# A change to a kernel

A Trainium2 kernel in raw Bass. Each change is traced through the code before it is run; then its result is given, and at the end why.

## The inputs

From the reference program:

~~~python
D_MODEL = 1024
BATCH = 1
SEQ = 512
DEPTH = 2
N_MIXERS = 2
N_RWKV = (DEPTH + N_MIXERS - 1) // N_MIXERS
N_MLA = DEPTH // N_MIXERS
NORM_EPS = 1e-6
RWKV_HEAD = 64
RWKV_HEADS = D_MODEL // RWKV_HEAD
DECAY_LORA = 64
ICLR_LORA = 64
VRES_LORA = 32
GATE_LORA = 160
GN_EPS = 64e-5
MLA_HEADS = 16
QK_NOPE = 64
QK_ROPE = 32
V_HEAD = 64
Q_LORA = 384
KV_LORA = 256
ROPE_THETA = 10000.0
Q_BLOCK = 128
N_EXPERTS = 16
EXPERT_FF = 1024
EC_CAPACITY = 2
kernel_name = 'hybrid_rwkv7_mla_ecmoe_encoder'
~~~

The reference program's inputs, by name, type and shape:

~~~text
x: float32 [1, 512, 1024]
positions: int32 [1, 512]
norm_mix_g: float32 [2, 1024]
norm_ffn_g: float32 [2, 1024]
rw_mu: float32 [1, 6, 1024]
rw_wr: float32 [1, 1024, 1024]
rw_wk: float32 [1, 1024, 1024]
rw_wv: float32 [1, 1024, 1024]
rw_wo: float32 [1, 1024, 1024]
rw_w0: float32 [1, 2, 1024]
rw_w1: float32 [1, 2, 1024, 64]
rw_w2: float32 [1, 2, 64, 1024]
rw_a0: float32 [1, 2, 1024]
rw_a1: float32 [1, 2, 1024, 64]
rw_a2: float32 [1, 2, 64, 1024]
rw_g1: float32 [1, 1024, 160]
rw_g2: float32 [1, 160, 1024]
rw_kk: float32 [1, 1024]
rw_ka: float32 [1, 1024]
rw_rk: float32 [1, 16, 64]
rw_gn_g: float32 [1, 1024]
rw_gn_b: float32 [1, 1024]
rw_v0: float32 [0, 1024]
rw_v1: float32 [0, 1024, 32]
rw_v2: float32 [0, 32, 1024]
mla_w_in: float32 [1, 1024, 672]
mla_q_norm_g: float32 [1, 384]
mla_kv_norm_g: float32 [1, 256]
mla_w_uq: float32 [1, 384, 1536]
mla_w_ukv: float32 [1, 256, 2048]
mla_q_head_g: float32 [1, 96]
mla_k_head_g: float32 [1, 96]
mla_w_o: float32 [1, 1024, 1024]
moe_router: float32 [2, 1024, 16]
moe_w_gate: float32 [2, 16, 1024, 1024]
moe_w_up: float32 [2, 16, 1024, 1024]
moe_w_down: float32 [2, 16, 1024, 1024]
~~~

## The kernel

This version passes the check below. Parts that the changes do not touch are left out, as marked.

~~~python
from contextlib import ExitStack
import numpy as np
import concourse.bass as bass
from concourse import mybir
F32 = mybir.dt.float32
I32 = mybir.dt.int32
ALU = mybir.AluOpType
ACT = mybir.ActivationFunctionType
AX = mybir.AxisListType.X
P = 128
D = 1024
S = 512
NT = S // P
# ... lines 14 to 19 left out
NPAIR = D // (2 * HEAD)
DECAY = -float(np.exp(-0.5))
CH = 64
NCH = S // CH
LOADS = 6 * 16
LEVELS = 5
# ... lines 26 to 36 left out
NB = 8
# ... lines 38 to 41 left out
class Jobs:
    def __init__(self, order):
        self.at, self.count = {}, [0] * NB
        for name, bank in order:
            self.count[bank] += 1
            self.at[name] = (bank, self.count[bank])
    def __getitem__(self, name):
        return self.at[name]
def trunk(nc, a):
    with ExitStack() as ctx:
        sem = lambda name: ctx.enter_context(nc.semaphore(name))
        sb = lambda name, shape, dt=F32: ctx.enter_context(nc.sbuf_tensor(name, shape, dt))
# ... lines 54 to 63 left out
        def place(start):
            at = [start]
            def take(*shape):
                n = int(np.prod(shape))
                v = arena[:, at[0]:at[0] + n]
                at[0] += n
                assert at[0] <= ARENA, at[0]
                if len(shape) > 1:
                    names = "abcde"[:len(shape)]
                    v = v.rearrange(f"p ({' '.join(names)}) -> p {' '.join(names)}",
                                    **{c: s for c, s in zip(names, shape)})
# ... lines 75 to 81 stand in the diff
        common = place(0)
        x_sb = common(NT, D)
        h_tok = common(NT, D)
        hT = common(ND, S)
        AFTER_H = common.at[0]
        pre = place(AFTER_H)
        gain_row = pre(D)
        vec_rows = pre(P)
        w1_sb = pre(ND, 2 * LORA)
# ... lines 91 to 102 left out
        strict_incl = [body(2, CH) for _ in range(2)]
        lower4 = body(2, CH)
        level_mask = body(LEVELS, CH)
        eye = body(CH)
# ... lines 107 to 112 left out
        AR = [[body(2, NCH, CH) for _ in range(2)] for _ in range(2)]
        AQ = [body(2, NT, 2, CH) for _ in range(2)]
        LRB = [body(2, NT, 3, CH) for _ in range(2)]
        MRK = [body(2, NT, 2, CH) for _ in range(2)]
# ... lines 117 to 119 left out
        blocks = [[body(2, NT, CH) for _ in range(2)] for _ in range(LEVELS)]
        Um = [body(2, NT, CH) for _ in range(2)]
        inverse_at = body.at[0]
        Tm = body(2, 2, NT * CH)
        Xm = [body(2 * NT, CH) for _ in range(2)]
        over = place(inverse_at)
        PQ = [over(2, NT, 2, CH) for _ in range(2)]
        assert over.at[0] <= body.at[0]
        over = place(blocks_at)
        ZM = [over(2, NT, 2, CH) for _ in range(2)]
        states = over(2, NCH, CH)
        assert over.at[0] <= blocks_at + LEVELS * 2 * S
# ... lines 132 to 151 left out
        yT = hT
# ... lines 153 to 208 left out
        full = [sem(f"bank_full{b}") for b in range(NB)]
        free = [sem(f"bank_free{b}") for b in range(NB)]
# ... lines 211 to 274 left out
        ld_pair = sem("ld_pair")
# ... lines 276 to 310 left out
        def open_job(pe, jobs, name):
            b, n = jobs[name]
            if n > 1:
                pe.wait_ge(free[b], n - 1)
            return ps[b]
        def job_full(eng, jobs, name):
            b, n = jobs[name]
            eng.wait_ge(full[b], n)
            return ps[b]
        def job_read(eng, jobs, name):
            b, n = jobs[name]
            eng.wait_ge(free[b], n)
# ... lines 323 to 325 left out
        def norm_act(act, x_loaded):
# ... lines 327 to 331 left out
            for k in range(0, ND, 2):
                b = job_full(act, norm_jobs, k)
                nc.scalar.copy(hT[:, k, :], b[:, :]).then_inc(free[norm_jobs[k][0]], 1)
# ... lines 335 to 364 left out
        def pre_pe(pe):
            pe.wait_ge(ld_vec, 16 * 8)
            nc.tensor.transpose(ps[0][:, 0:V_N * ND], vec_rows[0:V_N * ND, :],
                                ident[0:V_N * ND, 0:V_N * ND]).then_inc(full[0], 1)
            pe.wait_ge(ld_lora, 16 * 6)
            for n, (name, w, m) in enumerate([("w", w1_sb, P), ("a", a1_sb, P), ("ga", g1_sb, P), ("gb", g1_sb, GATE - P)]):
                src = xmix[min(n, 2)]
                pe.wait_ge(mix_ready, ND * (min(n, 2) + 1))
                b = open_job(pe, pre_jobs, name)
# ... lines 374 to 385 left out
        def pre_dve(dve):
            job_full(dve, pre_jobs, "cols")
            nc.vector.tensor_copy(cols, ps[0][:, 0:V_N * ND])
            nc.vector.tensor_tensor(shift[:, :, 1:S - 1], hT[:, :, 0:S - 2], hT[:, :, 2:S], ALU.add)
# ... lines 390 to 395 left out
            for n, (row, buf) in enumerate(MIX):
                if n >= 3:
                    dve.wait_ge(full[pre_jobs[("w", "a", "gb")[n - 3]][0]], 1)
                for k in range(ND):
                    nc.vector.scalar_tensor_tensor(xmix[buf][:, k, :], shift[:, k, :],
                                                   cols[:, (V_MU + row) * ND + k:(V_MU + row) * ND + k + 1],
                                                   hT[:, k, :], ALU.mult, ALU.add).then_inc(mix_ready, 1)
            dve.wait_ge(gate_ready, 2)
            nc.vector.tensor_scalar(gate_a, gate_a, 0.5, 0.5, ALU.mult, ALU.add)
            nc.vector.tensor_scalar(gate_b[0:GATE - P, :], gate_b[0:GATE - P, :], 0.5, 0.5, ALU.mult, ALU.add)
# ... lines 406 to 418 left out
        half = [slice(n * CH, (n + 1) * CH) for n in range(2)]
        def masks_dve(dve):
# ... lines 421 to 426 left out
            nc.vector.memset(in_chunk.rearrange("p (c j) -> p c j", j=CH)[:, :, 0:1], 0.0)
# ... lines 428 to 431 left out
            xor64 = cx[:, 2 * P:2 * P + CH]
            for q in half:
# ... lines 434 to 437 left out
            nc.vector.tensor_scalar(eye, xor64, 1.0, None, ALU.is_lt)
            nc.vector.tensor_scalar(level_mask[:, 0, :], xor64, 4.0, None, ALU.is_lt)
            dve.drain()
            for d in range(2):
                nc.vector.tensor_tensor(lower4[:, d, :], strict_incl[1 - d][:, 0, :], level_mask[:, 0, :], ALU.mult)
            for n in range(1, LEVELS):
                nc.vector.tensor_scalar(cx[:, P:P + CH], xor64, float(2 ** (n + 2)), None, ALU.is_lt)
                dve.drain()
                nc.vector.scalar_tensor_tensor(level_mask[:, n, :], xor64, float(2 ** (n + 1)), cx[:, P:P + CH],
# ... lines 447 to 455 stand in the diff
                names = [f"w{piece[1]}", f"a{piece[1]}"]
            return [((x, u), PREP_BANK[x]) for x in names or []]
        order = []
        for u in range(NPAIR):
            order += [(("LR", 0, h, u), 2 + h) for h in range(2)] + [(("L", h, u), 6 + h) for h in range(2)]
            order += [(("LR", 1, h, u), 4 + h) for h in range(2)]
            order += [(("bonus", u), 6), (("vt", u), 7), (("at0", u), 0), (("bt0", u), 1)]
            order += [(("MR", 0, h, u), 2 + h) for h in range(2)]
            order += [(("kt0", u), 6), (("at1", u), 7), (("bt1", u), 0), (("kt1", u), 1)]
            order += [(("MR", 1, h, u), 4 + h) for h in range(2)]
# ... lines 466 to 484 stand in the diff
            alone += prep_jobs(piece, 0)
        pj = Jobs(alone + [(("v", 0), 6)])
        def bc(v, *shape):
            return v.to_broadcast(list(shape))
        flat = lambda v: v.rearrange("p m j -> p (m j)")
        chunks = lambda v: v.rearrange("p (c j) -> p c j", j=CH)
        by_head = lambda v: v.rearrange("p (m h j) -> p m h j", m=NT, h=2)
        token = lambda c: slice(c * CH, (c + 1) * CH)
        def proj_piece(pe, jb, name, u, k):
            n = {"r": 0, "k": 1, "v": 2}[name]
            b = open_job(pe, jb, (name, u)) if k == 0 else ps[jb[(name, u)][0]]
            last = nc.tensor.matmul(b[:, :], w_sl[:, n, k, :], xmix[n][:, k, :], start=(k == 0), stop=(k == ND - 1))
            if k == ND - 1:
                last.then_inc(full[jb[(name, u)][0]], 1)
        def prep_pe(pe, piece, jb, u):
            if piece[0] in ("r", "k"):
                for k in range(ND):
                    proj_piece(pe, jb, piece[0], u, k)
            if piece[0] == "kn":
                b = open_job(pe, jb, ("kn", u))
                pe.wait_ge(ksq_ready, u + 1)
                nc.tensor.matmul(b[:, :], head_ones, kraw, start=True, stop=True).then_inc(full[jb[("kn", u)][0]], 1)
            if piece[0] == "wa":
                d = piece[1]
                for kind, w, src, q in (("w", w2_sl, lora_w, half[d]), ("a", a2_sl, lora_a, half[1 - d])):
                    b = open_job(pe, jb, (f"{kind}{d}", u))
                    nc.tensor.matmul(b[:, :], w[q, :], src[q, :], start=True, stop=True).then_inc(full[jb[(f"{kind}{d}", u)][0]], 1)
        def prep_act(act, piece, jb, u):
            if piece[0] == "r":
                b = job_full(act, jb, ("r", u))
                nc.scalar.copy(rT, b[:, :]).then_inc(free[jb[("r", u)][0]], 1)
            if piece[0] == "k":
# ... lines 517 to 519 left out
                nc.scalar.copy(kT, b[:, :]).then_inc(free[jb[("k", u)][0]], 1)
# ... lines 521 to 523 left out
            if piece[0] == "wa":
# ... lines 525 to 532 left out
            if piece[0] == "cum":
                act.wait_ge(cum_ready, 2 * u + piece[1] + 1)
                if piece[1] == 0:
                    job_full(act, jb, ("kn", u))
# ... lines 537 to 540 left out
        def prep_cols(dve, pair):
            nc.vector.tensor_copy(pc.unsqueeze(2), cols.rearrange("p (g q) -> p g q", q=ND)[:, :, bass.ds(pair, 1)])
# ... lines 543 to 545 left out
        def prep_dve(dve, piece, jb, u, par):
            d = piece[1] if len(piece) > 1 else 0
            if piece[0] == "kn":
                job_read(dve, jb, ("k", u))
                nc.vector.tensor_scalar(kkn, kT, pc[:, V_KK:V_KK + 1], None, ALU.mult)
                b = job_full(dve, jb, ("kn", u))
                nc.vector.tensor_scalar(rk_cols, b[:, :], 1e-24, None, ALU.max).then_inc(knorm_clamped, 1)
                dve.drain().then_inc(free[jb[("kn", u)][0]], 1)
# ... lines 554 to 559 left out
            if piece[0] == "cum":
                job_read(dve, jb, (f"w{d}", u))
                nc.vector.tensor_scalar(tw, tw, 0.5 * DECAY, 0.5 * DECAY, ALU.mult, ALU.add)
                dve.drain()
                if d == 0:
                    nc.vector.tensor_tensor_scan(cs, in_chunk, tw, 0.0, ALU.mult, ALU.add)
                else:
                    nc.vector.tensor_tensor_scan(cs[:, ::-1], in_chunk, tw[:, ::-1], 0.0, ALU.mult, ALU.add)
                dve.drain()
                nc.vector.tensor_tensor(cx, cs, tw, ALU.subtract).then_inc(cum_ready, 1)
            if piece[0] == "rate":
                job_read(dve, jb, (f"a{d}", u))
                nc.vector.tensor_scalar(ta, ta, 0.5, 0.5, ALU.mult, ALU.add)
                dve.drain()
                nc.vector.tensor_scalar(tw, ta, -1.0, pc[:, V_KA:V_KA + 1], ALU.add, ALU.mult)
                nc.vector.tensor_tensor(ta, ta, kkn, ALU.mult)
                dve.drain()
                nc.vector.scalar_tensor_tensor(tw, tw, 1.0, kT, ALU.add, ALU.mult)
                dve.drain()
            if piece[0] == "ops" and 0 in piece[2]:
                dve.wait_ge(exps_ready, 2 * u + d + 1)
                job_read(dve, jb, ("r", u))
                nc.vector.tensor_tensor(AR[par][d][:, 1, :, :], chunks(rT), chunks(cs), ALU.mult)
                nc.vector.scalar_tensor_tensor(AR[par][d][:, 0, :, :], chunks(kkn), -1.0, chunks(cx), ALU.mult, ALU.mult)
# ... lines 584 to 586 left out
            if piece[0] == "ops" and 2 in piece[2]:
                if d == 0:
                    nc.vector.tensor_copy(rk_cols, tw)
                else:
                    nc.vector.tensor_tensor(rk_cols, rk_cols, tw, ALU.add)
                end = chunks(cs)[:, :, CH - 1:CH] if d == 0 else chunks(cs)[:, :, 0:1]
                nc.vector.tensor_copy(end_dec[par][:, d, :].unsqueeze(2), end)
# ... lines 594 to 597 left out
        def first_pe(pe):
            pe.wait_ge(ld_pair, LOADS)
            for piece in ALONE:
                prep_pe(pe, piece, pj, 0)
            for k in range(ND):
                proj_piece(pe, pj, "v", 0, k)
        def first_act(act):
# ... lines 605 to 607 left out
            nc.scalar.copy(vT, b[:, :])
# ... lines 609 to 612 left out
        def turn(pe, name, src):
            b = open_job(pe, rj, name)
            for m in range(NT):
                last = nc.tensor.transpose(b[:, m * P:(m + 1) * P], src(m), ident[:, :])
            last.then_inc(full[rj[name][0]], 1)
        def across(pe, kind, st, d, u):
            bs = [open_job(pe, rj, (kind, d, h, u)) for h in range(2)]
            for m in range(NT):
                for p in range(2):
                    c = 2 * m + p
                    last = [nc.tensor.matmul(bs[h][half[p], m * P:(m + 1) * P], st[half[h], token(c)],
                                             AR[u % 2][d][half[h], :, c, :], start=True, stop=True)
# ... lines 625 to 630 stand in the diff
                for m in range(NT):
                    for p in range(2):
                        o = (h * NT + m) * w
                        last = nc.tensor.matmul(b[half[p], o:o + w], st(half[p], h, m), mv(half[p], h, m), start=True, stop=True)
            last.then_inc(full[rj[name][0]], 1)
        def pairs_pe(pe):
            for u in range(NPAIR):
                more = u < NPAIR - 1
                if u:
                    pe.wait_ge(operands_ready, 2 * u)
                across(pe, "LR", Bt[0], 0, u)
                bs = [open_job(pe, rj, ("L", h, u)) for h in range(2)]
                for d in range(2):
                    for m in range(NT):
                        for p in range(2):
                            c = 2 * m + p
                            o = (d * NT + m) * CH
                            last = [nc.tensor.matmul(bs[h][half[p], o:o + CH], AR[u % 2][d][half[h], 0, c, :], Bt[d][half[h], token(c)],
# ... lines 649 to 652 left out
                b = open_job(pe, rj, ("bonus", u))
                nc.tensor.matmul(b[:, :], head_ones, rk_cols, start=True, stop=True).then_inc(full[rj[("bonus", u)][0]], 1)
                if u:
                    job_read(pe, rj, ("v", u - 1))
                plain = lambda v: (lambda m: v[:, m * P:(m + 1) * P])
                part_a = lambda d: plain(AR[u % 2][d][:, 0, :, :].rearrange("p c j -> p (c j)"))
                turn(pe, ("vt", u), plain(vT))
                turn(pe, ("at0", u), part_a(0))
                turn(pe, ("bt0", u), plain(Bt[0]))
                across(pe, "MR", Kt[0], 0, u)
                turn(pe, ("kt0", u), plain(Kt[0]))
                turn(pe, ("at1", u), part_a(1))
# ... lines 665 to 684 stand in the diff
                        prep_pe(pe, ("kn",), rj, u)
                        for k in range(4):
                            proj_piece(pe, rj, "r", u, k)
                    if lv == 2:
                        if u:
                            pe.wait_ge(ynorm_ready, u)
                            turn(pe, ("yT", u), plain(ysq))
                        for d in range(2):
                            job_read(pe, rj, ("vt", u))
# ... lines 694 to 701 stand in the diff
                            pe.wait_ge(blocks_ready, 12 * u + 2 * d + 2)
                        else:
# ... lines 704 to 720 stand in the diff
                    job_read(pe, rj, (f"at{d}", u))
                    bs = [open_job(pe, rj, ("PQ", d, h, u)) for h in range(2)]
                    for h in range(2):
                        for m in range(NT):
                            for q in half:
                                last = nc.tensor.matmul(bs[h][q, m * P:(m + 1) * P], Um[d][q, h, m, :],
                                                        AQ[d][q, h, m, :, :].rearrange("p a b -> p (a b)"), start=True, stop=True)
                        last.then_inc(full[rj[("PQ", d, h, u)][0]], 1)
                for d in range(2):
                    job_read(pe, rj, (f"kt{d}", u))
                    job_read(pe, rj, (f"bt{d}", u))
                    open_job(pe, rj, ("N", d, u))
                for m in range(NT):
                    for d in range(2):
                        for h in range(2):
                            last = nc.tensor.matmul(ps[4 + d][half[h], token(2 * m + d)], ktok[d][half[d], m, half[h]], vtok[half[d], m, half[h]],
                                                    start=(m == 0), stop=False, skip_group_check=True)
                last.then_inc(keys_added, 1)
                if more:
                    proj_piece(pe, rj, "v", u, 2)
                pe.wait_ge(keys_added, u + 1)
                for m in range(NT):
                    for d in range(2):
                        for h in range(2):
                            p = 1 - d
                            nc.tensor.matmul(ps[4 + d][half[h], token(2 * m + p)], ktok[d][half[p], m, half[h]], vtok[half[p], m, half[h]],
                                             start=False, stop=False, skip_group_check=True)
                for d in range(2):
                    for h in range(2):
                        job_read(pe, rj, ("PQ", d, h, u))
                    bs = [open_job(pe, rj, ("ZM", d, p, u)) for p in range(2)]
                    for m in range(NT):
                        for h in range(2):
                            last = [nc.tensor.matmul(bs[p][half[h], m * P:(m + 1) * P], PQ[d][half[p], h, m, 0, :],
                                                     LRB[d][half[p], h, m, 1:3, :].rearrange("p a b -> p (a b)"), start=True, stop=True)
# ... lines 756 to 758 left out
                for m in range(NT):
                    for d in range(2):
                        for h in range(2):
                            p = 1 - d
                            last = nc.tensor.matmul(ps[4 + d][half[h], token(2 * m + p)], LRB[d][half[p], h, m, 2, :], PQ[d][half[p], h, m, 1, :],
                                                    start=False, stop=False, skip_group_check=True)
                last.then_inc(corrections_added, 1)
                if more:
                    proj_piece(pe, rj, "v", u, 3)
                pe.wait_ge(corrections_added, u + 1)
                for m in range(NT):
                    for d in range(2):
                        for h in range(2):
                            last = nc.tensor.matmul(ps[4 + d][half[h], token(2 * m + d)], LRB[d][half[d], h, m, 2, :], PQ[d][half[d], h, m, 1, :],
# ... lines 773 to 775 left out
                for d in range(2):
                    for p in range(2):
                        job_read(pe, rj, ("ZM", d, p, u))
                ys = [open_job(pe, rj, ("y", h, u)) for h in range(2)]
                def out_part(mv, st, first):
                    for h in range(2):
                        for m in range(NT):
                            for q in half:
                                last = nc.tensor.matmul(ys[h][q, token(m)], st(q, h, m), mv(q, h, m), start=(first and m == 0),
                                                        stop=False, skip_group_check=True)
                    return last
                def out_state(n):
                    for h in range(2):
                        for d, c in ((0, n), (1, NCH - 1 - n)):
                            last = nc.tensor.matmul(ys[h][half[c % 2], token(c // 2)], ZM[d][half[h], c % 2, c // 2, 0, :],
                                                    states[half[h], d, n, :], start=False, stop=(n == NCH - 1), skip_group_check=True)
                        if n == NCH - 1:
                            last.then_inc(full[rj[("y", h, u)][0]], 1)
                for n in range(1, NCH):
                    for d in range(2):
                        pe.wait_ge(state_ready[d], (NCH - 1) * u + n)
                        c = (n, NCH - 1 - n)[d]
                        if n < NCH - 1:
                            for h in range(2):
                                last = nc.tensor.matmul(ps[4 + d][half[h], token(c)], ZM[d][half[h], c % 2, c // 2, 1, :], states[half[h], d, n, :],
                                                        start=False, stop=(n == NCH - 2), skip_group_check=True)
                            last.then_inc(chain_ready[d] if n < NCH - 2 else full[rj[("N", d, u)][0]], 1)
                    if n <= 2:
                        d = n - 1
                        out_part(lambda q, h, m: vtok[q, m, half[h]], lambda q, h, m: MRK[d][q, h, m, 1, :], n == 1)
                    if n == 3:
# ... lines 807 to 810 left out
                        b = open_job(pe, rj, ("g", u))
# ... lines 812 to 819 left out
                    if 3 <= n < NCH - 1 and more:
                        proj_piece(pe, rj, "v", u, n + 1)
        def last_y_pe(pe):
            pe.wait_ge(ynorm_ready, 1)
            for t in range(NT):
                last = nc.tensor.transpose(ps[0][:, t * P:(t + 1) * P], ysq[:, t * P:(t + 1) * P], ident[:, :])
# ... lines 826 to 829 left out
        def y_feature(act, bank, n, pair):
            act.wait_ge(full[bank], n)
            nc.scalar.activation(ytok_flat, ps[bank][:, :], ACT.Identity, bias=cols[:, bass.ds(pair + V_GNB * ND, 1)],
                                 scale=cols[:, bass.ds(pair + V_GNG * ND, 1)]).then_inc(free[bank], 1)
# ... lines 834 to 836 left out
        def pairs_act(act):
            for u in range(NPAIR):
                more = u < NPAIR - 1
                def turned(name, dst):
                    b = job_full(act, rj, (name, u))
                    nc.scalar.copy(dst, b[:, :] if len(dst.shape) == 2 else by_head(b[:, :])).then_inc(free[rj[(name, u)][0]], 1)
# ... lines 843 to 849 left out
                turned("kt1", flat(ktok[1]))
                if u:
                    y_square(act, u)
                for lv in range(LEVELS):
                    if lv == 0 and more:
                        prep_act(act, ("wa", 0), rj, u)
                    if lv == 2:
                        if u:
                            y_feature(act, *rj[("yT", u)], u - 1)
                        for d in range(2):
                            b = job_full(act, rj, ("x0", d, u))
# ... lines 861 to 870 stand in the diff
                        prep_act(act, ("kkn",), rj, u)
                        prep_act(act, ("cum", 0), rj, u)
                        prep_act(act, ("r",), rj, u)
                    if lv == 3 and more:
                        prep_act(act, ("wa", 1), rj, u)
                for h in range(2):
                    b = job_full(act, rj, ("PQ", 0, h, u))
                    nc.scalar.copy(PQ[0][:, h].rearrange("p m a j -> p (m a j)"), b[:, :]).then_inc(free[rj[("PQ", 0, h, u)][0]], 1)
                if more:
                    prep_act(act, ("cum", 1), rj, u)
                for n in range(NCH - 1):
# ... lines 882 to 886 left out
                    last = nc.scalar.activation(states[:, 1, n + 1, :], ps[rj[("N", 1, u)][0]][:, token(c)], ACT.Identity,
                                                scale=end_dec[u % 2][:, 1, c:c + 1])
                    last.then_inc(state_ready[1], 1)
                    if n == 4:
# ... lines 891 to 893 left out
                        nc.scalar.copy(gT, b[:, :]).then_inc(free[rj[("g", u)][0]], 1)
                act.drain().then_inc(free[rj[("N", 1, u)][0]], 1)
                if more:
                    b = job_full(act, rj, ("v", u))
                    job_read(act, rj, ("bonus", u))
                    nc.scalar.copy(vT, b[:, :]).then_inc(free[rj[("v", u)][0]], 1)
                for h in range(2):
                    b = job_full(act, rj, ("y", h, u))
                    nc.scalar.copy(ytok[:, :, h, :], b[:, 0:256].rearrange("p (t v) -> p t v", t=NT)).then_inc(free[rj[("y", h, u)][0]], 1)
        def y_rstd(pool, n):
            pool.wait_ge(yvar_ready, n)
            nc.gpsimd.tensor_scalar(stat2, stat2, 1.0 / HEAD, GN_EPS, ALU.mult, ALU.add)
            pool.drain()
            nc.gpsimd.tensor_tensor(rstd8, stat2, mhalf[:, 0:8], ALU.pow).then_inc(yrstd_ready, 1)
        def pairs_pool(pool):
            for u in range(NPAIR):
                def take_blocks(lv, d):
                    nc.gpsimd.tensor_tensor(blocks[lv][d].rearrange("p h m j -> p (h m) j"), LRB[d].rearrange("p h m a j -> p (h m) a j")[:, :, 0, :],
                                            bc(level_mask[:, lv, :].unsqueeze(1), P, 2 * NT, CH), ALU.mult).then_inc(blocks_ready, 1)
                for d in range(2):
                    for h in range(2):
                        job_read(pool, rj, ("LR", d, h, u))
                    take_blocks(0, d)
                    pool.drain()
                    nc.gpsimd.tensor_tensor(Um[d].rearrange("p h m j -> p (h m) j"), blocks[0][d].rearrange("p h m j -> p (h m) j"),
                                            bc(eye.unsqueeze(1), P, 2 * NT, CH), ALU.add).then_inc(blocks_ready, 1)
                for lv in range(1, LEVELS):
# ... lines 921 to 925 left out
        def y_centre(dve):
            nc.vector.tensor_reduce(stat, y3, AX, ALU.add)
# ... lines 928 to 930 left out
            nc.vector.tensor_tensor(y3, y3, bc(stat.unsqueeze(2), P, 8, HEAD), ALU.subtract).then_inc(ycen_ready, 1)
        def y_variance(dve, n):
            dve.wait_ge(ysq_ready, n)
            nc.vector.tensor_reduce(stat2, ysq.rearrange("p (g v) -> p g v", v=HEAD), AX, ALU.add).then_inc(yvar_ready, 1)
        def y_scale(dve, n):
            dve.wait_ge(yrstd_ready, n)
            nc.vector.tensor_tensor(ysq.rearrange("p (g v) -> p g v", v=HEAD), y3, bc(rstd8.unsqueeze(2), P, 8, HEAD), ALU.mult).then_inc(ynorm_ready, 1)
        def y_finish(dve, bank, n, parity, dst):
            dve.wait_ge(free[bank], n)
            nc.vector.tensor_tensor(ytok_flat, ytok_flat, bonus[parity], ALU.add)
            dve.drain()
            nc.vector.tensor_tensor(dst, ytok_flat, gT, ALU.mult).then_inc(ydone_ready, 1)
        def last_y_dve(dve):
# ... lines 944 to 946 left out
            y_finish(dve, 0, 1, 1, yT[:, NPAIR - 1, :])
        def pairs_dve(dve):
            for u in range(NPAIR):
                more = u < NPAIR - 1
                def masked(kind, d, dst):
                    for h in range(2):
                        name = (kind, d, h, u)
                        b = job_full(dve, rj, name)
                        nc.vector.tensor_tensor(dst[:, h, :, 0:2, :].rearrange("p m a j -> p m (a j)"), b[:, :].rearrange("p (m x) -> p m x", m=NT),
                                                bc(strict_incl[d].rearrange("p a j -> p (a j)").unsqueeze(1), P, NT, P), ALU.mult).then_inc(free[rj[name][0]], 1)
                if more:
                    prep_cols(dve, u + 1)
                masked("LR", 0, LRB[0])
                for h in range(2):
                    name = ("L", h, u)
                    b = job_full(dve, rj, name)
                    nc.vector.tensor_tensor(Tm[:, h].rearrange("p d (m j) -> p d m j", j=CH), b[:, :].rearrange("p (d m j) -> p d m j", d=2, j=CH),
                                            bc(lower4.unsqueeze(2), P, 2, NT, CH), ALU.mult).then_inc(free[rj[name][0]], 1)
                masked("LR", 1, LRB[1])
                b = job_full(dve, rj, ("bonus", u))
                nc.vector.tensor_tensor(bonus[u % 2], b[:, :], vT, ALU.mult).then_inc(free[rj[("bonus", u)][0]], 1)
                masked("MR", 0, MRK[0])
                if u:
                    for h in range(2):
                        job_read(dve, rj, ("y", h, u - 1))
                    y_centre(dve)
                masked("MR", 1, MRK[1])
# ... lines 974 to 981 stand in the diff
                        prep_dve(dve, ("cum", 0), rj, u, (u + 1) % 2)
                    if lv == 1 and u:
                        y_scale(dve, u)
                    if lv == 1 and more:
                        prep_dve(dve, ("kn",), rj, u, (u + 1) % 2)
                    if lv == 2 and more:
                        prep_dve(dve, ("kkn",), rj, u, (u + 1) % 2)
                        prep_dve(dve, ("rate", 0), rj, u, (u + 1) % 2)
                    if lv == 3 and more:
                        prep_dve(dve, ("ops", 0, (0, 1, 2)), rj, u, (u + 1) % 2)
                    if lv == 3 and u:
                        y_finish(dve, *rj[("yT", u)], (u - 1) % 2, y_out[u % 2])
                    if lv == 4 and more:
# ... lines 995 to 999 left out
                for d in range(2):
                    for p in range(2):
                        name = ("ZM", d, p, u)
                        b = job_full(dve, rj, name)[:, :].rearrange("p (m a j) -> p m a j", m=NT, a=2)
                        nc.vector.tensor_tensor(ZM[d][:, p, :, 1, :], b[:, :, 1, :], bc(eye.unsqueeze(1), P, NT, CH), ALU.add)
                        nc.vector.tensor_tensor(ZM[d][:, p, :, 0, :], b[:, :, 0, :],
                                                AR[u % 2][d][:, 1, :, :].rearrange("p (m z) j -> p m z j", z=2)[:, :, p, :], ALU.add).then_inc(free[rj[name][0]], 1)
                for n in range(NCH - 1):
# ... lines 1008 to 1011 left out
                    nc.vector.tensor_scalar(states[:, 0, n + 1, :], ps[rj[("N", 0, u)][0]][:, token(n)], end_dec[u % 2][:, 0, n:n + 1], None,
                                            ALU.mult).then_inc(state_ready[0], 1)
                    if n in (1, 3, 5) and more:
                        prep_dve(dve, ("ops", 1, (n // 2,)), rj, u, (u + 1) % 2)
                dve.drain().then_inc(free[rj[("N", 0, u)][0]], 1)
        def pair_loads(sp, pair):
            c = bass.ds(pair * P, P)
            for n, w in enumerate(("rw_wr", "rw_wk", "rw_wv")):
                sp.dma_start(w_sl[:, n], a[w][0].rearrange("(k p) n -> p k n", p=P)[:, :, c]).then_inc(ld_pair, 16)
            sp.dma_start(w2_sl, a["rw_w2"][0].rearrange("e k n -> (e k) n")[:, c]).then_inc(ld_pair, 16)
            for e in range(2):
                sp.dma_start(a2_sl[half[1 - e], :], a["rw_a2"][0, e][:, c]).then_inc(ld_pair, 16)
# ... lines 1024 to 1027 left out
        oj = Jobs([((t, z), (2 * t + z) % NB) for t in range(NT) for z in range(2)])
        def out_pe(pe, n):
# ... lines 1030 to 1032 left out
            for t in range(NT):
                for z in range(2):
                    b = open_job(pe, oj, (t, z))
                    for k in range(ND):
                        last = nc.tensor.matmul(b[:, :], yT[:, k, t * P:(t + 1) * P], wo_sb[:, k, z * 512:(z + 1) * 512],
                                                start=(k == 0), stop=(k == ND - 1))
                    last.then_inc(full[oj[(t, z)][0]], 1)
        def out_dve(dve, n):
            if n == 0:
                dve.wait_ge(ld_x2, 16 * NT)
            for t in range(NT):
                for z in range(2):
                    b = job_full(dve, oj, (t, z))
                    xs = x_sb[:, t, z * 512:(z + 1) * 512]
                    nc.vector.tensor_tensor(xs, xs, b[:, :], ALU.add).then_inc(free[oj[(t, z)][0]], 1)
# ... lines 1048 to 1059 left out
        route_jobs = Jobs([("lg", 0), ("at", 1), ("st", 2)])
        def route_pe(pe, layer):
            pe.wait_ge(ld_router[layer], 32)
            for t in range(NT):
                for k in range(ND):
                    last = nc.tensor.matmul(ps[0][:, t * NE:(t + 1) * NE], hT[:, k, t * P:(t + 1) * P], router_sb[:, k, :],
# ... lines 1066 to 1083 left out
        def route_dve(dve):
# ... lines 1085 to 1088 left out
            nc.vector.tensor_tensor(logit, lg, rmax.unsqueeze(2).to_broadcast([P, NT, NE]), ALU.subtract).then_inc(logit_ready, 1)
# ... lines 1090 to 1094 left out
            nc.vector.tensor_tensor(aff[:, :, 0:NE], logit, rmax.unsqueeze(2).to_broadcast([P, NT, NE]), ALU.mult).then_inc(aff_ready, 1)
# ... lines 1096 to 1109 left out
            nc.vector.tensor_scalar(cumT[0:NE, :], cumT[0:NE, :], -1.0, None, ALU.add).then_inc(slot_ready, 1)
# ... lines 1111 to 1150 left out
        def moe_pe(pe, it, layer, more):
            def chunk_into(bank, c, st):
# ... lines 1153 to 1158 left out
                last.then_inc(full[bank] if c % 2 else chunk_used[layer], 1)
# ... lines 1160 to 1198 left out
        def moe_act(act, it):
            for z in range(2):
                filled(act, z, it, 0)
                nc.scalar.copy(xeT[:, 4 * z:4 * z + 4, :].rearrange("p k s -> p (k s)"), ps[z][:, :]).then_inc(free[z], 1)
            def half_tanh(e):
# ... lines 1204 to 1206 left out
                nc.scalar.activation(th, ps[3][:, :], ACT.Tanh, scale=0.5).then_inc(tanh_ready, 1)
            def hidden(e):
                filled(act, 7, it, e + 1)
                nc.scalar.copy(hidT[e].rearrange("p (z k) s -> p k z s", z=2),
                               ps[7][:, :].rearrange("p (k z s) -> p k z s", k=4, z=2)).then_inc(free[7], 1)
# ... lines 1212 to 1222 left out
        def moe_dve(dve, it, more):
            filled(dve, 2, it, 0)
            nc.vector.tensor_copy(combT, ps[2][:, :]).then_inc(free[2], 1)
            for e in range(2):
                dve.wait_ge(tanh_ready, it * 2 + (e + 1))
                nc.vector.scalar_tensor_tensor(th, th, 1.0, ps[3][:, :], ALU.add, ALU.mult).then_inc(free[3], 1)
                dve.drain()
                filled(dve, 4, it, e + 1)
                nc.vector.scalar_tensor_tensor(hid[e].rearrange("p (k q) -> p q k", k=4), th.rearrange("p (q k) -> p q k", k=4), 0.5,
                                               ps[4][:, :].rearrange("p (q k) -> p q k", k=4), ALU.mult, ALU.mult).then_inc(free[4], 1)
# ... lines 1233 to 1237 left out
            for j, (b, n) in enumerate(comb_at):
                t, z = divmod(j, 2)
                filled(dve, b, it, n)
                xs = x_sb[:, t, z * 512:(z + 1) * 512]
                nc.vector.tensor_tensor(xs, xs, ps[b][:, :], ALU.add).then_inc(free[b], 1)
# ... lines 1243 to 1288 left out
        def mla_in_act(act):
            for t, z in CB:
                w = 512 if z == 0 else QL + KVL + ROPE - 512
                b = job_full(act, mj, (t, z))
                nc.scalar.copy(c_tok[:, t, z * 512:z * 512 + w], b[:, 0:w]).then_inc(free[mj[(t, z)][0]], 1)
# ... lines 1294 to 1317 left out
        def mla_in_dve(dve):
# ... lines 1319 to 1339 left out
            nc.vector.tensor_scalar(ang, ang, -1.0, float(np.pi / 2), ALU.mult, ALU.add).then_inc(red_ready, 1)
# ... lines 1341 to 1389 left out
        def keys_act(act, jobs, u, v):
            if u > 0:
                act.wait_ge(full[jobs[("Tk", u - 1, 1)][0]], jobs[("Tk", u - 1, 1)][1])
            for z in range(2):
# ... lines 1394 to 1397 left out
                nc.scalar.copy(v[:, 2 * z:2 * z + 2, :, :].rearrange("p t h v -> p (t h) v"), kv[:, :, NOPE:]).then_inc(free[jobs[("kv", u, z)][0]], 1)
        def queries_act(act, jobs, u):
            if u > 0:
                act.wait_ge(full[jobs[("Tq", u - 1, 1)][0]], jobs[("Tq", u - 1, 1)][1])
            for z in range(2):
                b = job_full(act, jobs, ("q", u, z))
                nc.scalar.activation(q_sq[:, 4 * z:4 * z + 4, :].rearrange("p g c -> p (g c)"), b[:, 0:4 * QK], ACT.Square).then_inc(qksq_ready, 1)
                nc.scalar.copy(q_tok[:, 4 * z:4 * z + 4, :].rearrange("p g c -> p (g c)"), b[:, 0:4 * QK]).then_inc(free[jobs[("q", u, z)][0]], 1)
# ... lines 1406 to 1411 left out
        def keys_sum_dve(dve, u):
# ... lines 1413 to 1415 left out
            nc.vector.tensor_tensor(kss.rearrange("p (t h) -> p t h", h=2), kss.rearrange("p (t h) -> p t h", h=2),
                                    krope_ss.unsqueeze(2).to_broadcast([P, NT, 2]), ALU.add).then_inc(qkss_ready, 1)
# ... lines 1418 to 1437 left out
        def queries_dve(dve, jobs, u):
            dve.wait_ge(qksq_ready, 2 * u + 2)
            nc.vector.tensor_reduce(qss, q_sq, AX, ALU.add).then_inc(qkss_ready, 1)
# ... lines 1441 to 1512 left out
        def attn_act(act, it):
            for u in range(2):
# ... lines 1515 to 1527 left out
                for h in range(2):
                    for t in (0, 2):
                        b = job_full(act, aj, ("PT", u, h, t))
                        nc.scalar.copy(probT[h][:, t, :], b[:, :]).then_inc(free[aj[("PT", u, h, t)][0]], 1)
# ... lines 1532 to 1534 left out
                nc.scalar.copy(hT[:, bass.ds(it * 2 + u, 1), :].rearrange("p a s -> p (a s)"), b[:, :]).then_inc(free[aj[("o", u)][0]], 1)
# ... lines 1536 to 1725 left out
        def _(sp):
            load_x(sp, ld_x)
            load_gain(sp, 0)
            for dst, w, swap in ((w1_sb, "rw_w1", 0), (a1_sb, "rw_a1", 1)):
                for e in range(2):
                    sp.dma_start(dst[:, :, half[e ^ swap]], a[w][0, e].rearrange("(k p) n -> p k n", p=P)).then_inc(ld_lora, 16)
# ... lines 1732 to 1757 left out
            sp.wait_ge(ld_pair, LOADS * NPAIR)
            sp.wait_ge(ld_gate, 16 * 2 * NPAIR)
            sp.dma_start(yT[:, 0:NPAIR - 1, :], y_dram[0:NPAIR - 1].rearrange("k p s -> p k s")).then_inc(ld_y, 16)
# ... lines 1761 to 1813 left out
~~~

## The check

Each version is built for the chip and then run in the instruction-level simulator with its race detector on. The run must end, and the outputs must be finite and agree with the reference within bounds. A version can fail by a data race, a semaphore race, a deadlock, NaN or inf, wrong values, a read of memory that it has not written, or a refusal by the build. The simulator fills memory that was never written with NaN and refuses most reads of bytes that still belong to an earlier tile.

## Change 1, to the kernel above

~~~diff
--- before.py
+++ after.py
@@ -75,7 +75,9 @@
                 return v
             take.at = at
             return take
-        ps = [ctx.enter_context(nc.psum_tensor(f"bank{b}", [P, 512], F32)) for b in range(NB)]
+        banks06 = ctx.enter_context(nc.psum_tensor("banks06", [P, 6 * 512], F32))
+        ps = [banks06[:, b * 512:(b + 1) * 512] for b in range(6)]
+        ps += [ctx.enter_context(nc.psum_tensor(f"bank{b}", [P, 512], F32)) for b in range(6, NB)]
         RING0 = ARENA - RING * CHUNK
         ring = [arena[:, RING0 + s * CHUNK:RING0 + (s + 1) * CHUNK].rearrange("p (k n) -> p k n", k=4)
                 for s in range(RING)]
@@ -447,9 +449,10 @@
                                                ALU.is_ge, ALU.mult)
                 dve.drain()
         FILL = [("wa", 0), ("k",), ("kn",), ("r",), ("wa", 1)]
+        LAST = LEVELS - 1
         ALONE = [("wa", 0), ("k",), ("kn",), ("kkn",), ("r",), ("cum", 0), ("rate", 0), ("ops", 0, (0, 1, 2)), ("wa", 1), ("cum", 1),
                  ("rate", 1), ("ops", 1, (0, 1, 2))]
-        PREP_BANK = {"r": 7, "k": 6, "kn": 4, "w0": 4, "a0": 5, "w1": 4, "a1": 5}
+        PREP_BANK = {"r": 6, "k": 6, "kn": 7, "w0": 6, "a0": 7, "w1": 7, "a1": 6}
         def prep_jobs(piece, u):
             names = {"r": ["r"], "k": ["k"], "kn": ["kn"]}.get(piece[0])
             if piece[0] == "wa":
@@ -466,19 +469,19 @@
             more = u < NPAIR - 1
             for piece in FILL[:4] if more else []:
                 order += prep_jobs(piece, u)
-            order += [(("yT", u), 5)] if u else []
+            order += [(("yT", u), 7)] if u else []
             order += [(("x0", 0, u), 6), (("x0", 1, u), 7)]
             order += prep_jobs(FILL[4], u) if more else []
             for lv in range(LEVELS):
-                order += [(("X", lv, d, u), d) for d in range(2)]
-                if lv < LEVELS - 1:
-                    order += [(("T", lv, d, u), d) for d in range(2)]
-                order += [(("U", lv, d, u), 2 + d) for d in range(2)]
+                order += [(("X", lv, d, u), 2 * d) for d in range(2)]
+                if lv < LAST:
+                    order += [(("T", lv, d, u), 2 * d) for d in range(2)]
+                order += [(("U", lv, d, u), {0: (4, 0), LAST: (0, 4)}.get(lv, (4, 5))[d]) for d in range(2)]
             order += [(("PQ", d, h, u), 2 * d + h) for d in range(2) for h in range(2)]
             order += [(("N", d, u), 4 + d) for d in range(2)]
             order += [(("ZM", d, p, u), 2 * d + p) for d in range(2) for p in range(2)]
-            order += [(("v", u), 6)] if more else []
-            order += [(("g", u), 7), (("y", 0, u), 0), (("y", 1, u), 1)]
+            order += [(("v", u), 7)] if more else []
+            order += [(("g", u), 6), (("y", 0, u), 0), (("y", 1, u), 1)]
         rj = Jobs(order)
         alone = []
         for piece in ALONE:
@@ -625,6 +628,20 @@
                             for h in range(2)]
             for h in range(2):
                 last[h].then_inc(full[rj[(kind, d, h, u)][0]], 1)
+        def two_banks(name):
+            b = rj[name][0]
+            return banks06[:, b * 512:(b + 2) * 512].rearrange("p (h n) -> p h n", h=2)[:, :, 0:NT * CH]
+        def swapped(p, h, there):
+            return half[1 - p if there and h else p]
+        def inverse_step(pe, name, there, lands, st, mv):
+            open_job(pe, rj, name)
+            v = two_banks(name)
+            for m in range(NT):
+                for h in range(2):
+                    for p in range(2):
+                        q = swapped(p, h, there)
+                        last = nc.tensor.matmul(v[swapped(p, h, lands), h, token(m)], st(q, h, m), mv(q, h, m), start=True, stop=True)
+            last.then_inc(full[rj[name][0]], 1)
         def within(pe, name, w, st, mv):
             b = open_job(pe, rj, name)
             for h in range(2):
@@ -665,20 +682,24 @@
                 turn(pe, ("bt1", u), plain(Bt[1]))
                 turn(pe, ("kt1", u), plain(Kt[1]))
                 across(pe, "MR", Kt[1], 1, u)
+                if more:
+                    pe.wait_ge(ld_pair, (u + 2) * LOADS)
+                    prep_pe(pe, ("wa", 0), rj, u)
+                job_read(pe, rj, ("kt1", u))
                 for lv in range(LEVELS):
                     for d in range(2):
                         if lv == 0:
                             for h in range(2):
                                 job_read(pe, rj, ("L", h, u))
+                                if d:
+                                    job_read(pe, rj, ("MR", 0, h, u))
                             pe.wait_ge(blocks_ready, 12 * u + 2 * d + 1)
                         else:
                             job_read(pe, rj, ("T", lv - 1, d, u))
                             pe.wait_ge(blocks_ready, 12 * u + 4 + 2 * (lv - 1) + d + 1)
-                        within(pe, ("X", lv, d, u), CH, lambda q, h, m: blocks[lv][d][q, h, m, :],
-                               lambda q, h, m: Tm[q, h, d, token(m)])
+                        inverse_step(pe, ("X", lv, d, u), False, lv > 0, lambda q, h, m: blocks[lv][d][q, h, m, :],
+                                     lambda q, h, m: Tm[q, h, d, token(m)])
                     if lv == 0 and more:
-                        pe.wait_ge(ld_pair, (u + 2) * LOADS)
-                        prep_pe(pe, ("wa", 0), rj, u)
                         for k in range(2):
                             proj_piece(pe, rj, "k", u, k)
                     if lv == 1 and more:
@@ -694,8 +715,10 @@
                             for h in range(2):
                                 job_read(pe, rj, ("MR", d, h, u))
                             within(pe, ("x0", d, u), CH, lambda q, h, m: MRK[d][q, h, m, 0, :], lambda q, h, m: vtok[q, m, half[h]])
-                    if lv >= 3 and more:
-                        proj_piece(pe, rj, "v", u, lv - 3)
+                    if lv == 3 and more:
+                        prep_pe(pe, ("wa", 1), rj, u)
+                    if lv == 4 and more:
+                        proj_piece(pe, rj, "v", u, 0)
                     for d in range(2):
                         job_read(pe, rj, ("X", lv, d, u))
                         if lv == 0:
@@ -704,17 +727,30 @@
                             job_read(pe, rj, ("U", lv - 1, d, u))
                         xs = lambda q, h, m: Xm[d][q, h * NT + m, :]
                         us = lambda q, h, m: Um[d][q, h, m, :]
-                        if lv < LEVELS - 1:
-                            within(pe, ("T", lv, d, u), CH, us, xs)
-                        within(pe, ("U", lv, d, u), CH, xs, us)
+                        if lv < LAST:
+                            inverse_step(pe, ("T", lv, d, u), lv > 0, False, us, xs)
+                        if lv == 0 and d == 0:
+                            for h in range(2):
+                                job_read(pe, rj, ("MR", 1, h, u))
+                        if lv in (0, LAST):
+                            inverse_step(pe, ("U", lv, d, u), lv > 0, lv == 0, xs, us)
+                        else:
+                            b = open_job(pe, rj, ("U", lv, d, u))
+                            for m in range(NT):
+                                for h in range(2):
+                                    for p in range(2):
+                                        q = swapped(p, h, True)
+                                        last = nc.tensor.matmul(b[q, (h * NT + m) * CH:(h * NT + m + 1) * CH], xs(q, h, m), us(q, h, m),
+                                                                start=True, stop=True)
+                            last.then_inc(full[rj[("U", lv, d, u)][0]], 1)
                     if lv == 0 and more:
                         for k in range(2, ND):
                             proj_piece(pe, rj, "k", u, k)
                     if lv == 1 and more:
                         for k in range(4, ND):
                             proj_piece(pe, rj, "r", u, k)
-                    if lv == 2 and more:
-                        prep_pe(pe, ("wa", 1), rj, u)
+                if more:
+                    proj_piece(pe, rj, "v", u, 1)
                 for d in range(2):
                     job_read(pe, rj, ("U", LEVELS - 1, d, u))
                     job_read(pe, rj, ("x0", d, u))
@@ -861,10 +897,14 @@
                             nc.scalar.copy(AQ[d].rearrange("p h m a j -> p (h m) a j")[:, :, 1, :], chunks(b[:, :])).then_inc(free[rj[("x0", d, u)][0]], 1)
                     for d in range(2):
                         if lv < LEVELS - 1:
-                            b = job_full(act, rj, ("T", lv, d, u))
-                            nc.scalar.copy(Tm[:, :, d, :], b[:, :].rearrange("p (h x) -> p h x", h=2)).then_inc(free[rj[("T", lv, d, u)][0]], 1)
+                            job_full(act, rj, ("T", lv, d, u))
+                            nc.scalar.copy(Tm[:, :, d, :], two_banks(("T", lv, d, u))).then_inc(free[rj[("T", lv, d, u)][0]], 1)
                         b = job_full(act, rj, ("U", lv, d, u))
-                        nc.scalar.copy(Um[d].rearrange("p h m j -> p (h m j)"), b[:, :]).then_inc(free[rj[("U", lv, d, u)][0]], 1)
+                        if lv in (0, LAST):
+                            nc.scalar.copy(Um[d].rearrange("p h m j -> p h (m j)"),
+                                           two_banks(("U", lv, d, u))).then_inc(free[rj[("U", lv, d, u)][0]], 1)
+                        else:
+                            nc.scalar.copy(Um[d].rearrange("p h m j -> p (h m j)"), b[:, :]).then_inc(free[rj[("U", lv, d, u)][0]], 1)
                     if lv == 0 and more:
                         prep_act(act, ("k",), rj, u)
                     if lv == 1 and more:
@@ -974,8 +1014,9 @@
                 for lv in range(LEVELS):
                     for d in range(2):
                         name = ("X", lv, d, u)
-                        b = job_full(dve, rj, name)
-                        nc.vector.tensor_tensor(Xm[d], chunks(b[:, :]), bc(eye.unsqueeze(1), P, 2 * NT, CH), ALU.add).then_inc(free[rj[name][0]], 1)
+                        job_full(dve, rj, name)
+                        nc.vector.tensor_tensor(Xm[d].rearrange("p (h m) j -> p h m j", h=2), two_banks(name).rearrange("p h (m j) -> p h m j", j=CH),
+                                                bc(eye.unsqueeze(1).unsqueeze(1), P, 2, NT, CH), ALU.add).then_inc(free[rj[name][0]], 1)
                     if lv == 0 and u:
                         y_variance(dve, u)
                     if lv == 0 and more:
~~~

### Trace

1. Hunks in order, what each alters.
 - ps: banks 0-5 become slices of one PSUM tensor `banks06` [P, 3072]; 6 and 7 stay separate.
 - PREP_BANK: preparation jobs go to banks 6/7 only; `LAST` = 4.
 - order: yT to 7; X and T to lead bank 2*d; U to (4,0) at level 0, (0,4) at LAST, (4,5) between; v to 7, g to 6.
 - New `two_banks`, `swapped`, `inverse_step`.
 - pairs_pe: ("wa",0) moves before the levels, a kt1 wait and MR waits are added, ("wa",1) moves to level 3, v pieces 0 and 1 move.
 - pairs_act, pairs_dve: T, X and the outer U are read through `two_banks`.

2. PSUM space and shapes. 6*512*4 = 12288 bytes plus two banks of 2048 is 16384, exactly the 16 KiB per partition. Every 512-column slice is one bank. `two_banks` takes b*512 to (b+2)*512 with b in {0,2,4}, at most 3072, then 0:256 of each bank. Each matmul writes 64 columns inside one bank. The reads are by ScalarE and VectorE, which may read PSUM; the Trainium skill's advanced-details page says one instruction may read several banks. T: `Tm[:, :, d, :]` is [P,2,256] against [P,2,256]. X: [P,2,4,64] on output, input and broadcast eye. U: [P,2,256] both sides. The shapes agree.

3. Does the per-bank order match the PE order on 6 and 7? Bank 6 by list after kt0: w0, k, r, x0-0, a1, g. PE: wa0 before the levels gives w0; k pieces 0-1 and 2-7 in level 0; r in level 1; x0-0 in level 2; a1 in level 3; g at n == 3. Bank 7 by list after at1: a0, kn, yT, x0-1, w1, v. PE: a0; kn in level 1; yT and x0-1 in level 2; w1 in level 3; v piece 0 in level 4. Both match. For u = 7, bank 6 has kt0, x0-0, g and bank 7 at1, yT, x0-1. The standalone pass gives bank 6 w0, k, r, a1, v and bank 7 a0, kn, w1, as the PE issues them.

4. Are accumulation groups cut by another start in their bank? k spans level 0 in bank 6 with no other bank-6 job between. r spans level 1 while kn used bank 7 earlier. v uses k = 0 (level 4), 1 (after the levels), 2 and 3, then n+1 = 4..7 for n = 3..6: all eight pieces once. Nothing else opens bank 7 in that span, since g is in 6.

5. Second banks have no job count of their own. Does something order each first write?
 - X(0,0) writes 0 and 1. `open_job` on bank 0 waits for bt1; bank 1 held kt1, closed by `job_read(pe, rj, ("kt1", u))`.
 - X(0,1) writes 2 and 3, last MR0 h 0 and 1. Under `if d:` both are waited.
 - T(0,d) reuses X's pair after `job_read(pe, rj, ("X", lv, d, u))`; one VectorE instruction read both banks.
 - U(0,0) writes 4 and 5, last MR1; the loop `job_read(pe, rj, ("MR", 1, h, u))` covers both.
 - U(0,1) writes 0 and 1. Bank 0's list runs X(0,0), T(0,0), U(0,1), so `open_job` waits for T(0,0)'s single read of both banks.

6. Middle levels. X(1,0) opens bank 0 after U(0,1) is read. U(1,0) uses 4, whose predecessor U(0,0) is read. U(1,1) uses 5, whose count knows only MR1 h1, yet bank 5 holds half of U(0,0). Could it be overwritten early? At level 1, d = 0, `job_read(pe, rj, ("U", lv - 1, d, u))` already waits for U(0,0); PE order carries that to d = 1. Bank 5 is safe.

7. Last level and after. Bank 0: X(4,0), then U(4,0), behind the X read. U(4,1) writes 4 and 5; U(3,0) was waited at d = 0 and U(3,1) at d = 1. PQ(0,1) opens bank 1, whose count lags at kt1, but the PE has just waited `("U", LEVELS - 1, 0, u)`. PQ(1,h) takes 2 and 3, last X(4,1), read before U(4,1). N(1) in 5 follows the wait for U(4,1) in the PQ loop. ZM and y then use counted banks.

8. Is the half swap consistent? Initial Um, blocks and X(0) are plain. T(0): there False, lands False. U(0): reads plain, lands True, so head 1 of Um sits in the other half. X(1): blocks and Tm plain, lands True, so Xm head 1 is swapped. T(1): there True reads swapped Xm and Um, lands plain for the next X. U(1): reads rows q and writes rows q, swapped throughout. Levels 2 and 3 repeat. X(4) swapped; U(4): there True, lands False, plain, as PQ's `Um[d][q, h, m, :]` with AQ[q] needs. Both operands of each matmul share q. The eye added to swapped Xm comes from `xor64`, whose half-wise build is partly left out; the old code used it on both halves as the same 64x64 identity, and the swap needs only that.

9. Row tiles into one bank and quadrant. The skill's PSUM page says two row tiles colliding there raise an error. In `inverse_step`, bank h = 0 gets half p from rows p. Bank h = 1 with lands True gets half 1-p from rows p; with there True and lands False it gets half p from rows 1-p. Each quadrant thus has one row tile per job, for all m, and jobs are separated by a read. Middle U writes half q from rows q. No pair collides.

10. Cycles of waits. PE wa0 needs kt0 and at1, copied by ScalarE, which later reads w0 and a0 at level 0. r needs k, copied at the end of ScalarE level 0 after U(0,1), already issued. x0-0 in level 2 needs r, read at the end of ScalarE level 1, behind kkn and cum 0, which need VectorE's kn and cum; VectorE reaches kn after X(1), issued earlier. x0-1 needs yT read, which `y_feature` does before x0. w1 and a1 need x0, read before T(2). v needs w1, read in ScalarE level 3. X(1,0) needs U(0,1), whose full precedes it. No cycle in printed lines.

11. SBUF reuse. ScalarE rewrites Um only after U is full, behind T on the PE; matmuls complete in program order by the skill's TensorE page. VectorE rewrites Xm after the next X is full. Tm is rewritten after T full, behind X. The earlier `ld_pair` wait depends on SP gating lines left out; nothing printed makes it depend on level 0.

12. Weighing. The riskiest new access is U(4,1) and U(1,1) in bank 5, whose count does not know about two-bank jobs; the U(lv-1) waits and, for N, the U(LAST,1) wait close it. Hidden SP gates and any hard-coded bank number remain a small doubt. The forecast is a pass.

Verdict before the run: it passes the check (chance of passing: 85 in 100).

### Result

The version passed the check. It also gave the right result on a Trainium2 chip.

## Why change 1 passed

A near version failed with a data race:

~~~text
PsumBankConflict: PSUM bank conflict (core 0): DVE READ(quad) and the earlier PE WRITE(quad) both use PSUM bank 0, partitions 0-31, and nothing orders them: the earlier instruction is PE instruction #248 and engine DVE is only synchronized with PE instructions through #235.
Prior Instruction I-816 :  PE Matmult out=[dt.float32@quad_set+448:[[2048, 64], [1, 64]]] in=[dt.float32@arena_set+31552:[[52224, 64], [1, 64]], dt.float32@arena_set+25664:[[52224, 64], [1, 64]]] start_tensor_calc=True stop_tensor_calc=True tile_size=(64, 64) tile_position=(0, 0) 
[cut]
~~~

From that version to this one (the hunks that bear on the fault; 4 others are left out):

~~~diff
--- before.py
+++ after.py
@@ -76,7 +76,7 @@
             take.at = at
             return take
-        quad = ctx.enter_context(nc.psum_tensor("quad", [P, 4 * 512], F32))
-        ps = [quad[:, b * 512:(b + 1) * 512] for b in range(4)]
-        ps += [ctx.enter_context(nc.psum_tensor(f"bank{b}", [P, 512], F32)) for b in range(4, NB)]
+        banks06 = ctx.enter_context(nc.psum_tensor("banks06", [P, 6 * 512], F32))
+        ps = [banks06[:, b * 512:(b + 1) * 512] for b in range(6)]
+        ps += [ctx.enter_context(nc.psum_tensor(f"bank{b}", [P, 512], F32)) for b in range(6, NB)]
         RING0 = ARENA - RING * CHUNK
         ring = [arena[:, RING0 + s * CHUNK:RING0 + (s + 1) * CHUNK].rearrange("p (k n) -> p k n", k=4)
@@ -469,17 +470,17 @@
             for piece in FILL[:4] if more else []:
                 order += prep_jobs(piece, u)
-            order += [(("yT", u), 5)] if u else []
+            order += [(("yT", u), 7)] if u else []
             order += [(("x0", 0, u), 6), (("x0", 1, u), 7)]
             order += prep_jobs(FILL[4], u) if more else []
             for lv in range(LEVELS):
-                order += [(("X", lv, d, u), d) for d in range(2)]
-                if lv < LEVELS - 1:
-                    order += [(("T", lv, d, u), d) for d in range(2)]
-                order += [(("U", lv, d, u), 2 + d) for d in range(2)]
+                order += [(("X", lv, d, u), 2 * d) for d in range(2)]
+                if lv < LAST:
+                    order += [(("T", lv, d, u), 2 * d) for d in range(2)]
+                order += [(("U", lv, d, u), {0: (4, 0), LAST: (0, 4)}.get(lv, (4, 5))[d]) for d in range(2)]
             order += [(("PQ", d, h, u), 2 * d + h) for d in range(2) for h in range(2)]
             order += [(("N", d, u), 4 + d) for d in range(2)]
             order += [(("ZM", d, p, u), 2 * d + p) for d in range(2) for p in range(2)]
-            order += [(("v", u), 6)] if more else []
-            order += [(("g", u), 7), (("y", 0, u), 0), (("y", 1, u), 1)]
+            order += [(("v", u), 7)] if more else []
+            order += [(("g", u), 6), (("y", 0, u), 0), (("y", 1, u), 1)]
         rj = Jobs(order)
         alone = []
@@ -628,15 +629,17 @@
             for h in range(2):
                 last[h].then_inc(full[rj[(kind, d, h, u)][0]], 1)
-        def crossed(z):
-            return quad[:, 2 * z * 512:2 * (z + 1) * 512].rearrange("p (h n) -> p h n", h=2)
-        def inverse_step(pe, z, name, d, moved, st, mv):
+        def two_banks(name):
+            b = rj[name][0]
+            return banks06[:, b * 512:(b + 2) * 512].rearrange("p (h n) -> p h n", h=2)[:, :, 0:NT * CH]
+        def swapped(p, h, there):
+            return half[1 - p if there and h else p]
+        def inverse_step(pe, name, there, lands, st, mv):
             open_job(pe, rj, name)
+            v = two_banks(name)
             for m in range(NT):
                 for h in range(2):
                     for p in range(2):
-                        q = half[1 - p if moved[0] and h else p]
-                        o = half[1 - p if moved[1] and h else p]
-                        last = nc.tensor.matmul(crossed(z)[o, h, (d * NT + m) * CH:(d * NT + m + 1) * CH], st(q, h, m), mv(q, h, m),
-                                                start=True, stop=True)
+                        q = swapped(p, h, there)
+                        last = nc.tensor.matmul(v[swapped(p, h, lands), h, token(m)], st(q, h, m), mv(q, h, m), start=True, stop=True)
             last.then_inc(full[rj[name][0]], 1)
         def within(pe, name, w, st, mv):
@@ -686,13 +692,13 @@
                             for h in range(2):
                                 job_read(pe, rj, ("L", h, u))
+                                if d:
+                                    job_read(pe, rj, ("MR", 0, h, u))
                             pe.wait_ge(blocks_ready, 12 * u + 2 * d + 1)
                         else:
                             job_read(pe, rj, ("T", lv - 1, d, u))
                             pe.wait_ge(blocks_ready, 12 * u + 4 + 2 * (lv - 1) + d + 1)
-                        inverse_step(pe, 0, ("X", lv, d, u), d, (0, lv > 0), lambda q, h, m: blocks[lv][d][q, h, m, :],
+                        inverse_step(pe, ("X", lv, d, u), False, lv > 0, lambda q, h, m: blocks[lv][d][q, h, m, :],
                                      lambda q, h, m: Tm[q, h, d, token(m)])
                     if lv == 0 and more:
-                        pe.wait_ge(ld_pair, (u + 2) * LOADS)
-                        prep_pe(pe, ("wa", 0), rj, u)
                         for k in range(2):
                             proj_piece(pe, rj, "k", u, k)
@@ -720,10 +728,20 @@
                         xs = lambda q, h, m: Xm[d][q, h * NT + m, :]
                         us = lambda q, h, m: Um[d][q, h, m, :]
-                        if lv < LEVELS - 1:
-                            inverse_step(pe, 0, ("T", lv, d, u), d, (lv > 0, 0), us, xs)
-                        if lv == 0:
+                        if lv < LAST:
+                            inverse_step(pe, ("T", lv, d, u), lv > 0, False, us, xs)
+                        if lv == 0 and d == 0:
                             for h in range(2):
-                                job_read(pe, rj, ("MR", 0, h, u))
-                        inverse_step(pe, 1, ("U", lv, d, u), d, (lv > 0, lv < LEVELS - 1), xs, us)
+                                job_read(pe, rj, ("MR", 1, h, u))
+                        if lv in (0, LAST):
+                            inverse_step(pe, ("U", lv, d, u), lv > 0, lv == 0, xs, us)
+                        else:
+                            b = open_job(pe, rj, ("U", lv, d, u))
+                            for m in range(NT):
+                                for h in range(2):
+                                    for p in range(2):
+                                        q = swapped(p, h, True)
+                                        last = nc.tensor.matmul(b[q, (h * NT + m) * CH:(h * NT + m + 1) * CH], xs(q, h, m), us(q, h, m),
+                                                                start=True, stop=True)
+                            last.then_inc(full[rj[("U", lv, d, u)][0]], 1)
                     if lv == 0 and more:
                         for k in range(2, ND):
@@ -881,8 +899,11 @@
                         if lv < LEVELS - 1:
                             job_full(act, rj, ("T", lv, d, u))
-                            nc.scalar.copy(Tm[:, :, d, :], crossed(0)[:, :, d * 256:(d + 1) * 256]).then_inc(free[rj[("T", lv, d, u)][0]], 1)
-                        job_full(act, rj, ("U", lv, d, u))
-                        nc.scalar.copy(Um[d].rearrange("p h m j -> p h (m j)"),
-                                       crossed(1)[:, :, d * 256:(d + 1) * 256]).then_inc(free[rj[("U", lv, d, u)][0]], 1)
+                            nc.scalar.copy(Tm[:, :, d, :], two_banks(("T", lv, d, u))).then_inc(free[rj[("T", lv, d, u)][0]], 1)
+                        b = job_full(act, rj, ("U", lv, d, u))
+                        if lv in (0, LAST):
+                            nc.scalar.copy(Um[d].rearrange("p h m j -> p h (m j)"),
+                                           two_banks(("U", lv, d, u))).then_inc(free[rj[("U", lv, d, u)][0]], 1)
+                        else:
+                            nc.scalar.copy(Um[d].rearrange("p h m j -> p (h m j)"), b[:, :]).then_inc(free[rj[("U", lv, d, u)][0]], 1)
                     if lv == 0 and more:
                         prep_act(act, ("k",), rj, u)
@@ -995,6 +1016,5 @@
                         name = ("X", lv, d, u)
                         job_full(dve, rj, name)
-                        b = crossed(0)[:, :, d * 256:(d + 1) * 256].rearrange("p h (m j) -> p h m j", j=CH)
-                        nc.vector.tensor_tensor(Xm[d].rearrange("p (h m) j -> p h m j", h=2), b,
+                        nc.vector.tensor_tensor(Xm[d].rearrange("p (h m) j -> p h m j", h=2), two_banks(name).rearrange("p h (m j) -> p h m j", j=CH),
                                                 bc(eye.unsqueeze(1).unsqueeze(1), P, 2, NT, CH), ALU.add).then_inc(free[rj[name][0]], 1)
                     if lv == 0 and u:
~~~

The fragile place is the direction pair d = 0 and d = 1. The near version wrote both through `crossed(z)` into the same two banks, at columns `(d * NT + m) * CH`, while its job table counted X(d) under bank `d`. Opening X(lv,1) therefore waited only on bank 1's count, which does not include the read of X(lv,0). In the message the PE output `quad_set+448` is d = 1, m = 3, h = 0, in bank 0. That matmul is the thirteenth of its job, and #248 is thirteen after #235, so DVE was synchronized through the end of X(lv,0) and its read is `crossed(0)` for X(lv,0); the message does not name the level.

The columns differ. The rule, from the message and the PSUM skill page, goes by bank and 32-partition quadrant, so disjoint columns still conflict.

Now `order += [(("X", lv, d, u), 2 * d) for d in range(2)]` with `two_banks` gives d = 0 banks 0 and 1, and d = 1 banks 2 and 3. PE may write X(lv,1) while DVE reads X(lv,0). Middle U jobs get banks 4 and 5, one each. U(0,1) reuses 0 and 1 behind the T(0,0) read, and U(4,1) reuses 4 and 5 behind the waits for U(3,0) and U(3,1). Uncounted second banks are closed by `job_read` of MR, kt1 and the previous X, T or U, or, as for U(0,1), by `open_job` on the lead bank.

The trace in hindsight. The forecast was right. Steps 5 to 7 decided it: they followed each pair's first write to a read, including the bank whose count lags (bank 5 at U(1,1), bank 1 at PQ(0,1)). The overlap of X(lv,1) writes with the X(lv,0) read, the near version's fault, was never asked as its own question; the bank assignments in steps 1 and 5 imply the answer. Step 8 leaned on left-out lines for `eye`, and step 11 on left-out SP gating. The pass settles that the earlier `ld_pair` wait does not deadlock and that no left-out hard-coded bank number broke the check.

To carry over. When a job spans two PSUM banks but is counted under one, check each bank's last reader before every write, and treat a PE write of one direction and another engine's read of the other, at different columns of one bank and quadrant, as conflicting unless something orders them.
